# A change to a kernel

A Trainium2 kernel in raw Bass. Each change is traced through the code before it is run; then its result is given, and at the end why.

## The inputs

From the reference program:

~~~python
D_MODEL = 1024
BATCH = 1
SEQ = 2048
DEPTH = 1
DEC_BATCH = 1
DEC_SEQ = 64
PAST_LEN = 512
CHUNK = 64
D_MIX = D_MODEL
D_SSD = D_MIX // 2
P_SSD = 64
H_SSD = D_SSD // P_SSD
G_SSD = 2
HG_SSD = H_SSD // G_SSD
N_STATE = 64
CONV_W = 4
D_CONV = D_SSD + 2 * G_SSD * N_STATE
D_ATT = D_MIX - D_SSD
HD_ATT = 64
H_ATT = D_ATT // HD_ATT
Q_BLOCK = 128
D_IN = D_SSD + D_CONV + H_SSD + 3 * D_ATT + H_ATT
N_EGROUPS = 4
EXPERTS_PER_GROUP = 4
N_EXPERTS = N_EGROUPS * EXPERTS_PER_GROUP
TOP_K = 2
D_EXPERT = D_MODEL // 2
MOE_BLOCK = 256
EPS = 1e-6
NEG_BIG = -1e30
kernel_name = 'hymba_ssd_fox_hmoe_stream_step'
~~~

The reference program's inputs, by name, type and shape:

~~~text
x_prompt: float32 [1, 2048, 1024]
x_sample: float32 [1, 64, 1024]
c_prompt: float32 [1, 1024]
c_sample: float32 [1, 1024]
cache_k: float32 [1, 1, 512, 8, 64]
cache_v: float32 [1, 1, 512, 8, 64]
cache_logf: float32 [1, 1, 512, 8]
state_conv: float32 [1, 1, 3, 768]
state_ssm: float32 [1, 1, 8, 64, 64]
norm1_w: float32 [1, 1024]
w_ada: float32 [1, 1024, 6144]
b_ada: float32 [1, 6144]
w_in: float32 [1, 1024, 2832]
conv_w: float32 [1, 4, 768]
conv_b: float32 [1, 768]
dt_bias: float32 [1, 8]
a_log: float32 [1, 8]
d_skip: float32 [1, 8]
ssd_norm_w: float32 [1, 512]
f_bias: float32 [1, 8]
attn_norm_w: float32 [1, 512]
w_out: float32 [1, 1024, 1024]
norm2_w: float32 [1, 1024]
w_rg: float32 [1, 1024, 4]
b_rg: float32 [1, 4]
w_re: float32 [1, 4, 1024, 4]
b_re: float32 [1, 4, 4]
w_gate: float32 [1, 16, 1024, 512]
w_up: float32 [1, 16, 1024, 512]
w_down: float32 [1, 16, 512, 1024]
final_norm_w: float32 [1024]
w_ada_f: float32 [1024, 2048]
b_ada_f: float32 [2048]
~~~

## The kernel

This version passes the check below. Parts that the changes do not touch are left out, as marked.

~~~python
from contextlib import ExitStack
import concourse.bass as bass
from concourse import mybir
F32 = mybir.dt.float32
F32R = mybir.dt.float32r
I32 = mybir.dt.int32
U32 = mybir.dt.uint32
ACT = mybir.ActivationFunctionType
ALU = mybir.AluOpType
AX = mybir.AxisListType
P = 128
D = 1024
KD = D // P
SEQ = 2048
DEC = 64
PAST = 512
NT_P = SEQ // P
NT = NT_P + 1
NT_K = NT + PAST // P
TP = NT * P
TK = NT_K * P
H = 8
HD = 64
NST = 64
# ... lines 25 to 34 left out
NE = 16
# ... lines 36 to 39 left out
R = NE + NG
NBLK = 48
NTAB = NBLK + 3
# ... lines 43 to 50 left out
    def sem(name):
        handles.append(nc.alloc_semaphore(prefix + name))
        return handles[-1]
# ... lines 54 to 91 left out
def modulation(nc, c, a, staged):
    CH = MOD_CH
    NFIRST = 4
    with ExitStack() as ctx:
# ... lines 96 to 102 left out
        sem = stage_semaphores(nc, ctx, "m_")
# ... lines 104 to 107 left out
        ps = [ctx.enter_context(nc.psum_tensor(f"mod_ps{i}", [P, 512], F32)) for i in range(4)]
        wsrc = a["w_ada"][0].rearrange("(k p) n -> p k n", p=P)
        row = lambda x: x.rearrange("(j p) -> j p", p=P)
# ... lines 111 to 120 left out
        def _(pool):
            for at, name in ((0, "dt_bias"), (H, "f_bias"), (2 * H, "a_log"), (3 * H, "d_skip")):
                pool.dma_start(c.params[:, at:at + H], a[name].broadcast_to([P, H])).then_inc(params_loaded, 16)
            pool.dma_start(c.b_router[:, 0:NG], a["b_rg"].broadcast_to([P, NG])).then_inc(params_loaded, 16)
            pool.dma_start(c.b_router[:, NG:R], a["b_re"].rearrange("a g e -> a (g e)").broadcast_to([P, NE])).then_inc(params_loaded, 16)
            pool.wait_ge(params_loaded, 96)
        @block.scalar
        def _(act):
            act.dma_start(crow[0:8, :], row(a["c_prompt"][0])).then_inc(small_loaded, 16)
            act.dma_start(crow[8:16, :], row(a["c_sample"][0])).then_inc(small_loaded, 16)
            for at, src in ((V_BADA, a["b_ada"][0]), (V_BADA + 48, a["b_ada_f"]), (V_N1, a["norm1_w"][0]),
                            (V_N2, a["norm2_w"][0]), (V_NF, a["final_norm_w"]), (V_SSDW, a["ssd_norm_w"][0]),
                            (V_ATTW, a["attn_norm_w"][0]), (V_CB, a["conv_b"][0])):
                n = src.shape[0] // P
                act.dma_start(vrow[at:at + n, :], row(src)).then_inc(small_loaded, 16)
# ... lines 136 to 174 left out
class StagedWeights:
    RING = 3
# ... lines 177 to 182 left out
    def load(self, sp, k):
        if k >= self.RING:
            sp.wait_ge(self.split, k - self.RING + 1)
        for lo, hi, src in self.chunks[k]:
            sp.dma_start(self.stage[:, k % self.RING, lo:hi], src).then_inc(self.loaded[k % self.RING], 16)
# ... lines 188 to 198 left out
def ssd_weights(nc, ctx, a):
    rows = lambda k, lo, hi: a["w_in"][0][k * P:(k + 1) * P, lo:hi]
    chunks = [[(0, H, rows(k, CA, CA + H)), (H, DTF, rows(k, C_F, C_F + H)), (DTF, WA, rows(k, 0, CA))] for k in range(KD)]
    return chunks, [ctx.enter_context(nc.sbuf_tensor(n, [P, KD, WA], F32R)) for n in ("wa_hi", "wa_lo")]
def ssd_branch(nc, c, a, weights, staged, qkv_weights):
    GW = WA // 3
    with ExitStack() as ctx:
        sb = lambda n, s, d=F32: ctx.enter_context(nc.sbuf_tensor(n, s, d))
        sem = stage_semaphores(nc, ctx, "a_")
# ... lines 208 to 249 left out
        def _(sp):
# ... lines 251 to 299 left out
            with nc.allow_non_contiguous_dma(reason="three rows"):
# ... lines 301 to 305 left out
            for pair, tile in ((0, 0), (1, 2)):
                qkv_weights.load_h(sp, c, pair, tile, qh_loaded)
# ... lines 308 to 320 left out
        def _(pe):
# ... lines 322 to 393 left out
            def ssm_out(tiles):
                pe.wait_ge(st_ready, tiles + 1)
                pe.wait_ge(y_ready, tiles + 1)
                for g in range(2):
                    for j in range(2):
                        at = (2 * g + j) * P
                        last = pe.transpose(p_y[:, at:at + P], state[:, at:at + P], c.ident[:])
# ... lines 401 to 417 left out
        def _(act):
# ... lines 419 to 426 left out
            def modulate(i, group, first=False):
# ... lines 428 to 432 left out
                if not first:
# ... lines 434 to 502 left out
            modulate(-1, 0, first=True)
# ... lines 504 to 528 left out
        def _(dve):
# ... lines 530 to 532 left out
            def normalize(i, first=False):
                dve.wait_ge(rs_ready, i + 2)
                if not first:
                    dve.wait_ge(xT_done, i + 1)
                dve.tensor_scalar(xn[:], x[:], st[:, 3:4], None, ALU.mult).then_inc(xn_ready, 1)
            def modulate(i, group, first=False):
                dve.wait_ge(xT_done, i + 2)
                if not first:
# ... lines 541 to 549 left out
            def step(i, nxt=True, front=True, back=True, group=0):
                if nxt and not back:
                    mean_square(i)
                if back:
# ... lines 554 to 556 left out
                    for t in range(CW - 1):
                        for q in range(NC):
                            w = c.vcol[:, V_CW + NC * t + q:V_CW + NC * t + q + 1]
                            src = xraw[:, q, t:t + P]
                            ins = dve.scalar_tensor_tensor(out=conv[:, q, :], in0=src, scalar=w, in1=conv[:, q, :], op0=ALU.mult, op1=ALU.add)
# ... lines 562 to 591 left out
                if front:
# ... lines 593 to 614 left out
                    rows = slice(0, P)
                    if isinstance(i, int) and i == LAST:
                        dve.memset(dt[DEC:P, :], 0.0)
                        dve.memset(dA[DEC:P, :], 0.0)
                        rows = slice(0, DEC)
                    dve.tensor_copy(dt[rows, :], t(0)[rows, 0:H])
                    dve.tensor_tensor(dA[rows, :], t(0)[rows, 0:H], c.neg_a[rows, :], ALU.mult).then_inc(dt_ready, 1)
                if nxt:
                    modulate(i, group)
                if back:
                    for part, (src, done) in enumerate(((p_y, yo_done), (p_xs, yd_done))):
                        dve.wait_ge(done, i)
                        if part == 0:
                            dve.wait_ge(y_stored, i * 16)
                            dve.tensor_tensor(heads(y[:]), heads(src[:]), wide(e_out[:, 0:H]), ALU.mult).then_inc(y_step, 1)
                        else:
                            dve.tensor_tensor(y[:], y[:], src[:], ALU.add).then_inc(y_step, 1)
# ... lines 632 to 637 left out
                    for g in range(2):
                        rows = slice(g * NST, (g + 1) * NST)
                        last = dve.tensor_copy(cdl[rows, :], e_out[rows, H + 4 * g:H + 4 * g + 4])
                    last.then_inc(st_step, 1)
                    dve.wait_ge(st_step, i * 2 - 1)
                    for g in range(2):
                        rows = slice(g * NST, (g + 1) * NST)
                        sv = state[rows, g * 256:(g + 1) * 256].rearrange("p (h d) -> p h d", d=HD)
                        last = dve.tensor_tensor(sv, sv, cdl[rows, :].unsqueeze(2).to_broadcast([NST, 4, HD]), ALU.mult)
# ... lines 647 to 649 left out
                    for g in range(2):
                        rows = slice(g * NST, (g + 1) * NST)
                        sv = state[rows, g * 256:(g + 1) * 256]
                        last = dve.tensor_tensor(sv, sv, p_s[rows, g * 256:(g + 1) * 256], ALU.add)
# ... lines 654 to 659 left out
            normalize(-1, first=True)
            for k in range(2):
                staged.take_lo(dve, k)
            modulate(-1, 0, first=True)
# ... lines 664 to 675 left out
            for g in range(2):
                rows = slice(g * NST, (g + 1) * NST)
                last = dve.tensor_copy(state[rows, g * 256:(g + 1) * 256], p_xs[rows, 0:256])
# ... lines 679 to 682 left out
class QkvWeights:
# ... lines 684 to 703 left out
    def load_h(self, sp, c, pair, tile, done, tiles=2):
        for dst, src in ((self.h_hi, c.h_hi), (self.h_lo, c.h_lo)):
            sp.dma_start(dst[:, pair, 0:tiles].bitcast(F32).rearrange("p t k m -> p t (k m)"),
                         src[tile:tile + tiles].rearrange("t p d -> p t d")).then_inc(done, 16)
def qkv_projection(nc, c, a, weights):
    CH = MOD_CH
    NCH = SEQ // 512
    RING, NB = 4, 3
# ... lines 712 to 715 left out
    for n in range(NCH + 1):
# ... lines 717 to 720 left out
        tiles += [dict(n=n, tile=4 * n + t, pair=PAIRS[n][t // 2], slot=t % 2) for t in ORDER[n]]
# ... lines 722 to 725 left out
    for n, pair, tile, count in ((0, 0, 4, 2), (0, 1, 8, 2), (1, 2, 10, 2), (1, 0, 12, 2), (2, 1, 14, 2), (2, 2, 16, 1)):
        last = max(x for x, t in enumerate(tiles) if t["n"] == n and t["pair"] == pair)
        refill[last] = (pair, tile, count)
# ... lines 729 to 731 left out
    acts = [(what, n) for n in range(4, 16) for what in ("first", "second", "turn")] + [("rows", 0)]
# ... lines 733 to 751 left out
    with ExitStack() as ctx:
        sb = lambda n, s, d=F32: ctx.enter_context(nc.sbuf_tensor("b_" + n, s, d))
        sem = stage_semaphores(nc, ctx, "b_")
# ... lines 755 to 763 left out
        p_mod = ctx.enter_context(nc.psum_tensor("b_pmod", [P, 512], F32))
# ... lines 765 to 790 left out
        def _(sp):
# ... lines 792 to 798 left out
            def store_unit(u):
# ... lines 800 to 802 left out
                for t, dq, dk in ((hi, c.q_hi, c.k_hi), (lo, c.q_lo, c.k_lo)):
                    src = t[:, u % RING, 0:w].bitcast(F32)
                    if un["kind"] == "cache":
                        tok = slice(TP + un["t"] * P, TP + (un["t"] + 1) * P)
                        sp.dma_start(dk[:, tok].rearrange("(j p) t -> p j t", p=P), src.rearrange("p (j t) -> p j t", t=P)).then_inc(unit_stored[u % RING], 16)
                    else:
                        j = un["j"]
                        dst = (dq if j < 4 else dk)[(j % 4) * P:(j % 4 + 1) * P, un["n"] * 512:un["n"] * 512 + w]
                        sp.dma_start(dst, src).then_inc(unit_stored[u % RING], 16)
# ... lines 812 to 822 left out
            for what, n in program():
                if what == "unit":
                    store_unit(n)
                elif what == "v":
                    if n in refill:
                        pair, tile, count = refill[n]
                        sp.wait_ge(v_done, n + 1)
                        weights.load_h(sp, c, pair, tile, h_loaded[pair], count)
# ... lines 831 to 838 left out
                elif what == "rows":
# ... lines 840 to 849 left out
        def _(pool):
            pool.wait_ge(f_stored, 32 * len(sums))
            for n in range(4, 16):
                src, at = (wsrc, n) if n < 12 else (wfsrc, n - 12)
                for half in range(2):
# ... lines 855 to 857 left out
                    pool.dma_start(wa[:, half], src[:, 4 * half:4 * half + 4, at * CH:(at + 1) * CH]).then_inc(wada_loaded[half], 16)
        @block.tensor
        def _(pe):
            seen = set()
            def unit(u):
                un = units[u]
                if un["kind"] == "cache":
# ... lines 865 to 868 left out
                    src = (k_rows, v)[t // 2]
                    for j in range(4):
                        last = pe.transpose(p_k[t % 2][:, j * P:(j + 1) * P], src[:, t % 2, j * P:(j + 1) * P], c.ident[:])
# ... lines 872 to 875 left out
                for pair in pairs:
                    if arrived[n, pair] and (n, pair) not in seen:
                        pe.wait_ge(h_loaded[pair], 32 * arrived[n, pair])
                    seen.add((n, pair))
# ... lines 880 to 894 left out
            def times_v(x):
# ... lines 896 to 898 left out
                for k in range(KD):
                    last = product3(pe, p_v[x % 2][:], h_hi[:, t["pair"], t["slot"], k, :], h_lo[:, t["pair"], t["slot"], k, :],
                                    w_hi[:, k, 8 * P:], weights.lo(k)[:, 8 * P:], k == 0, k == KD - 1)
                last.then_inc(v_done, 1)
            def turn_k(x):
# ... lines 904 to 909 left out
                at = (tiles[x]["tile"] % 4) * P
                for j in range(4):
                    last = pe.transpose(p_k[x % 2][:, j * P:(j + 1) * P], k32[:, j, at:at + P], c.ident[:])
                last.then_inc(kr_done, 1)
            for what, n in program():
# ... lines 915 to 920 left out
                elif what in ("first", "second"):
                    half = 0 if what == "first" else 1
# ... lines 923 to 942 left out
                elif what == "rows":
# ... lines 944 to 946 left out
        def _(act):
            def unit(u):
                w = width(u)
                un = units[u]
                src = bank_of(u)[:, 0:w]
# ... lines 952 to 954 left out
                if un["kind"] == "k":
# ... lines 956 to 960 left out
                    act.activation(k32[:, un["j"] - 4, 0:w], src, ACT.Copy).then_inc(k32_ready, 1)
                act.activation(hi[:, u % RING, 0:w], src, ACT.Copy, scale=HD ** -0.5 if un["kind"] == "q" else 1.0).then_inc(hi_ready, 1)
# ... lines 963 to 986 left out
        def _(dve):
# ... lines 988 to 993 left out
            for what, n in program():
                if what == "cache_f":
                    dve.wait_ge(cl_turned, 1)
                elif what == "sum":
                    lo_, hi_ = sums[n]
                    w = hi_ - lo_
                    src = p_mod[0:H, 0:PAST] if lo_ == TP else F[:, lo_:hi_]
                    init = 0.0 if lo_ in (0, TP) else F[:, TK - 1:TK] if lo_ == SEQ else F[:, lo_ - 1:lo_]
                    ones = f_ones if n == 0 else both[0:H, 0:w]
                    dve.tensor_tensor_scan(F[:, lo_:hi_], ones, src, init, ALU.mult, ALU.add).then_inc(summed, 1)
# ... lines 1004 to 1032 left out
                elif what == "rows":
                    dve.wait_ge(row_T, 1)
                    dve.tensor_copy(both[:, 0:P], p_mod[:, 0:P]).then_inc(row_out, 1)
def attention(nc, c, a, out_weights):
# ... lines 1037 to 1039 left out
    RING = 12
# ... lines 1041 to 1044 left out
    for h in range(H):
        for ch in chunks:
            ci = len(rounds)
            first_unit, first_piece, first_step, first_item = len(units), len(pieces), len(steps), len(items)
            for tile, k0, n, diag in ch:
                ps = range(len(pieces), len(pieces) + (n + 3) // 4)
                for x in ps:
                    at = 4 * (x - ps[0])
                    pieces.append(dict(unit=len(units), slot=x - ps[0], at=at, nk=min(4, n - at), last=x == ps[-1]))
# ... lines 1054 to 1075 left out
    first = [x for x in todo if chunk_of[x] < 1]
    spread = range(first[-1] + 1, rounds[NC_H]["pieces"][0])
# ... lines 1078 to 1081 left out
    def program():
        rows_given, group = 0, -1
        for x in first:
            yield "piece", x
        last_piece = first[-1]
        for i in range(len(items)):
            for x in sorted(piece_at[i]):
                while rows_given < chunk_of[x] - 1:
                    yield "row", rows_given
# ... lines 1091 to 1093 left out
            while rows_given < len(rounds) and row_from[rows_given] <= i and rounds[rows_given]["pieces"][-1] <= last_piece:
                yield "row", rows_given
                rows_given += 1
            while rows_given <= items[i]["chunk"]:
                yield "row", rows_given
# ... lines 1099 to 1112 left out
    with ExitStack() as ctx:
        sb = lambda n, s, d=F32: ctx.enter_context(nc.sbuf_tensor("c_" + n, s, d))
        sem = stage_semaphores(nc, ctx, "c_")
# ... lines 1116 to 1125 left out
        p_m = [ctx.enter_context(nc.psum_tensor(f"c_pm{i}", [P, 512], F32)) for i in range(2)]
# ... lines 1127 to 1142 left out
        NARROW = 4 * P
# ... lines 1144 to 1147 left out
        def _(sp):
            raw = lambda t: t.bitcast(F32)
            def load_max(h, q, k, done):
                s = h % 2
                rows = slice(h * HD, (h + 1) * HD)
                for dst, src in ((raw(q2[0:HD, s, q]), c.q_hi[rows, q]),
                                 (raw(km[0:HD, s, k]), c.k_hi[rows, k]), (raw(km[HD:, s, k]), c.f_k[h][:, k])):
                    sp.dma_start(dst, src).then_inc(done, 16)
            def load(h, q, k, tiles, done, past=True):
                s = h % 2
                rows = slice(h * HD, (h + 1) * HD)
                for dst, src in ((raw(q1[0:HD, s, q]), c.q_hi[rows, q]), (raw(q1[HD:P, s, q]), c.q_lo[rows, q]),
                                 (raw(k1[0:HD, s, k]), c.k_hi[rows, k]), (raw(k1[HD:P, s, k]), c.k_hi[rows, k]),
                                 (raw(k2[0:HD, s, k]), c.k_lo[rows, k]),
                                 (vv[:, s, tiles, :], c.v[tiles, :, rows].rearrange("t p d -> p t d"))):
                    sp.dma_start(dst, src).then_inc(done, 16)
                if past:
# ... lines 1165 to 1172 left out
            load(0, some, some, slice(0, 4), narrow_loaded, past=False)
# ... lines 1174 to 1189 left out
        def _(pool):
            first, rest = slice(0, NARROW), lambda t: slice(NARROW, t.shape[2])
            pool.memset(k2[HD:, 0, first].bitcast(F32), 0.0).then_inc(pool_consts, 1)
            pool.wait_ge(pool_consts, 1)
            pool.memset(k2[ROW:ROW + 1, 0, first].bitcast(F32), 1.0).then_inc(pool_consts, 1)
# ... lines 1195 to 1214 left out
        def _(pe):
            started = set()
            def piece(x):
                pc = pieces[x]
                u = units[pc["unit"]]
                h, s, d, w = u["h"], u["h"] % 2, u["diag"] - pc["at"], pc["nk"]
# ... lines 1221 to 1230 left out
                kc = slice(u["k0"] + pc["at"] * P, u["k0"] + (pc["at"] + w) * P)
# ... lines 1232 to 1240 left out
            def row(ci):
                w = rounds[ci]["n"] * P
                wait(pe, dg_ready, ci)
                p_x_free()
                emptied[:] = [row_ready, ci]
                pe.matmul(p_x[:, 0:w], ones_r[:], dg[:, ci % 2].rearrange("p j t -> p (j t)")[:, 0:w], start=True, stop=True).then_inc(row_done, 1)
# ... lines 1247 to 1297 left out
            for what, n in program():
                if what == "piece":
                    piece(n)
                elif what == "row":
                    row(n)
# ... lines 1303 to 1311 left out
        def _(act):
# ... lines 1313 to 1316 left out
            for what, n in program():
# ... lines 1318 to 1325 left out
                elif what == "times_v" and items[n]["last"]:
# ... lines 1327 to 1330 left out
                    first = P if rounds[ci]["tile0"] == 0 else 0
                    act.activation(odd[:, ci % 2, first:w], p_o[ci % 2][HD:, first:w], ACT.Copy).then_inc(odd_out, 1)
# ... lines 1333 to 1338 left out
        def _(dve):
            def reduce(x):
# ... lines 1341 to 1348 left out
                src = p_m[x % 2][:, 0:pc["nk"] * P]
                if many == 1:
                    dve.tensor_reduce(nm[:, ci % 2, j:j + 1], src, AX.X, ALU.max, negate=True).then_inc(mx_done, 1)
                else:
                    dve.tensor_reduce(mx[:, u % 2, pc["slot"]:pc["slot"] + 1], src, AX.X, ALU.max).then_inc(mx_done, 1)
# ... lines 1354 to 1371 left out
            for what, n in program():
                if what == "piece":
                    reduce(n)
                elif what == "row":
# ... lines 1376 to 1379 left out
                elif what == "times_v" and items[n]["last"]:
                    ci = items[n]["chunk"]
                    w = rounds[ci]["n"] * P
                    first = P if rounds[ci]["tile0"] == 0 else 0
                    wait(dve, odd_out, ci)
                    wait(dve, or_T, ci - 2)
                    if first:
                        dve.tensor_copy(ot[0:HD, ci % 2, 0:first], p_o[ci % 2][0:HD, 0:first])
                    dve.tensor_tensor(ot[0:HD, ci % 2, first:w], p_o[ci % 2][0:HD, first:w], odd[:, ci % 2, first:w], ALU.add).then_inc(ot_out, 1)
# ... lines 1389 to 1416 left out
def output_projection(nc, c, a, out_weights, weights, router):
    with ExitStack() as ctx:
        sb = lambda n, s, d=F32: ctx.enter_context(nc.sbuf_tensor("d_" + n, s, d))
        sem = stage_semaphores(nc, ctx, "d_")
# ... lines 1421 to 1425 left out
        rows = sb("rows", [P, 2, 3, D])
        x, x2, h2 = sb("x", [P, 2, D]), sb("x2", [P, D]), sb("h2", [P, D])
        hT, lgT, fold = sb("hT", [P, KD, P]), sb("lgT", [P, P]), sb("fold", [P, R])
        p_m = ctx.enter_context(nc.psum_tensor("d_pm", [P, 1024], F32))
# ... lines 1430 to 1446 left out
        LASTB = len(Router.BATCHES) - 1
        FIRST = [b + 1 for _, b in Router.BATCHES]
# ... lines 1449 to 1456 left out
        def is_tile(i):
            return not isinstance(i, int) or 0 <= i < NT
# ... lines 1459 to 1462 left out
        def _(sp):
# ... lines 1464 to 1473 left out
            def step(t, s, pair):
                if isinstance(t, int) and t == -2:
                    return
                if is_tile(t + 2):
                    load_mix(t + 2)
                if is_tile(t + 1):
                    load_x(t + 1, 1 - s)
                if t == -1:
                    for g in range(2):
                        for r, m in enumerate((M_G1, M_SC2, M_SH2)):
                            sp.dma_start(rows[:, g, r, :], mod_row(c, g, m)).then_inc(small_loaded, 16)
                if t == 0:
                    sp.wait_ge(iotas, 1)
                    sp.dma_start(c.slot_tok.rearrange("(p b) o -> p (b o)", p=P), empty[:].rearrange("p b o -> p (b o)")).then_inc(zeroed, 16)
# ... lines 1488 to 1490 left out
                if is_tile(t - 1):
# ... lines 1492 to 1502 left out
        def _(pool):
# ... lines 1504 to 1511 left out
            pool.wait_ge(scattered, 32 * Router.BATCHES[LASTB][0])
        @block.tensor
        def _(pe):
# ... lines 1515 to 1550 left out
            def step(t, s, pair):
                if is_tile(t + 1):
# ... lines 1553 to 1555 left out
                if is_tile(t):
# ... lines 1557 to 1559 left out
                if is_tile(t - 2):
# ... lines 1561 to 1566 left out
                if is_tile(t):
# ... lines 1568 to 1571 left out
                if is_tile(t - 2):
                    turn_logits(t - 2)
                if is_tile(t - 1):
# ... lines 1575 to 1579 left out
        def _(act):
# ... lines 1581 to 1610 left out
            def step(t, s, pair):
                if is_tile(t - 1):
# ... lines 1613 to 1618 left out
                if is_tile(t - 2):
                    act.wait_ge(hT_done, t - 1)
                    act.activation(hT[:, 0:4, :], p_t[:, 0:512].rearrange("p (k t) -> p k t", t=P), ACT.Copy).then_inc(hT_act, 1)
                if is_tile(t + 1):
                    weigh(t + 1)
                if is_tile(t - 1):
                    root2(t - 1)
                if is_tile(t + 1):
                    round_m(t + 1, 1 - s)
                if is_tile(t + 2):
                    scale(t + 2)
                if is_tile(t - 2):
# ... lines 1631 to 1644 left out
        def _(dve):
# ... lines 1646 to 1661 left out
            def norm2(i):
                group = 1 if isinstance(i, int) and i == LAST else 0
                dve.wait_ge(rs2, i + 1)
                wait(dve, h2_stored, i * 16)
                wait(dve, hT_done, i)
                dve.scalar_tensor_tensor(out=h2[:], in0=x2[:], scalar=st[:, 11:12], in1=rows[:, group, 1, :], op0=ALU.mult, op1=ALU.mult).then_inc(h2_scaled, 1)
                dve.wait_ge(h2_scaled, i + 1)
                dve.tensor_tensor(h2[:], h2[:], rows[:, group, 2, :], ALU.add).then_inc(h2_ready, 1)
            def normalize(i):
                dve.wait_ge(ssq, i + 1)
                dve.tensor_scalar(st[:, 2:4], st[:, 0:2], 1.0 / DS, EPS, ALU.mult, ALU.add).then_inc(ms, 1)
                dve.wait_ge(rs, i + 1)
                wait(dve, mT_done, i)
                for half in range(2):
                    cols = slice(half * DS, (half + 1) * DS)
                    last = dve.tensor_scalar(mixn[:, cols], mix[:, cols], st[:, 6 + half:7 + half], None, ALU.mult)
                last.then_inc(mixn_ready, 1)
            def residual(i, s, pair):
                group = 1 if isinstance(i, int) and i == LAST else 0
                wait(dve, x2_stored, i * 16)
                for half in range(2):
                    cols = slice(half * 512, (half + 1) * 512)
                    dve.wait_ge(prod_done, i * 2 + 1 + half)
                    dve.tensor_tensor(x2[:, cols], p_o[:, cols], rows[:, group, 0, cols], ALU.mult).then_inc(gated, 1)
                dve.wait_ge(gated, i * 2 + 2)
                dve.wait_ge(x_loaded[s], pair * 16 + 16)
                dve.tensor_tensor(x2[:], x2[:], x[:, s, :], ALU.add).then_inc(x2_ready, 1)
            def step(t, s, pair):
                if isinstance(t, int) and t == LAST - 1:
                    dve.wait_ge(x2_ready, LAST - 1)
                    dve.memset(x[DEC:P, 0, :], 0.0).then_inc(x_zeroed, 1)
                if is_tile(t - 2):
                    dve.wait_ge(hT_done, t - 1)
                    dve.tensor_copy(hT[:, 4:8, :], p_t[:, 512:1024].rearrange("p (k t) -> p k t", t=P)).then_inc(hT_dve, 1)
                if is_tile(t - 1):
                    dve.wait_ge(ssq2, t)
                    dve.tensor_scalar(st[:, 9:10], st[:, 8:9], 1.0 / D, EPS, ALU.mult, ALU.add).then_inc(ms2, 1)
                if is_tile(t + 1):
                    weigh(t + 1, 1 - s)
                if is_tile(t - 1):
                    norm2(t - 1)
                if is_tile(t + 2):
                    normalize(t + 2)
                if t in (-2, -1):
                    for half in (t + 2,):
                        cols = slice(half * 512, (half + 1) * 512)
                        for k in range(KD):
                            dve.wait_ge(rounded, half * KD + k + 1)
                            dve.tensor_tensor(w_lo[:, k, cols], out_weights.raw[:, k, cols], w_hi[:, k, cols].bitcast(F32), ALU.subtract).then_inc(split, 1)
                if isinstance(t, int) and t == 0:
                    dve.wait_ge(small_loaded, 16 * 6)
                for b in range(LASTB):
# ... lines 1714 to 1721 stand in the diff
                        dve.wait_ge(gap_ready, b + 1)
# ... lines 1723 to 1728 stand in the diff
                for b in range(LASTB + 1):
                    if t == FIRST[b]:
                        dve.wait_ge(lg_ready, Router.BATCHES[b][1])
                        router.subtract(dve, then, c, b, sub_ready)
                        dve.wait_ge(sub_ready, b + 1)
                        router.choose(dve, then, c, b, oh_ready)
                        dve.wait_ge(oh_ready, b + 1)
            dve.memset(empty[:], 0).then_inc(empty_set, 1)
            dve.memset(router.base[:, 0, :], 0.0)
            dve.tensor_reduce(fold[:], c.ident[:].rearrange("p (q r) -> p r q", q=4)[:, 0:R, :], AX.X, ALU.add).then_inc(fold_ready, 1)
            steps(step)(dve)
            dve.wait_ge(counted, LASTB + 1)
            dve.tensor_copy(router.both_counts(counts, LASTB), router.both_counts(p_lt, LASTB)).then_inc(counts_out, 1)
            dve.wait_ge(e_ready, LASTB + 1)
            dve.wait_ge(gap_ready, LASTB + 1)
            router.weigh(dve, then, c, LASTB)
            dve.wait_ge(counts_out, LASTB + 1)
# ... lines 1746 to 1752 stand in the diff
        w = max(b - a for a, b in self.BATCHES)
        self.io4, self.io16, self.reg = sb("io4", [P, NG]), sb("io16", [P, NE]), sb("reg", [P, NE])
        self.tok = sb("tok", [P, NT, 2, 4], I32)
        self.g4, self.e4, self.goh, self.mk = (sb(n, [P, w, NG]) for n in ("g4", "e4", "goh", "mk"))
        self.v = sb("v", [P, 10, w])
        self.ml, self.t16, self.oh1, self.oh2, self.oh, self.slot = (sb(n, [P, w, NE]) for n in ("ml", "t16", "oh1", "oh2", "oh", "slot"))
        self.base = sb("base", [P, NT + 1, NE])
        self.d, self.place, self.placed = sb("d", [P, w, 2]), sb("place", [P, w, 2], I32), sb("placed", [P, w, 2])
    def iotas(self, nc, pool):
        nc.gpsimd.iota(self.io4[:], pattern=[[1, NG]], base=0, channel_multiplier=0, allow_small_or_imprecise_dtypes=True)
        nc.gpsimd.iota(self.io16[:], pattern=[[1, NE]], base=0, channel_multiplier=0, allow_small_or_imprecise_dtypes=True)
        nc.gpsimd.iota(self.reg[:], pattern=[[NT * P, NE]], base=0, channel_multiplier=0, allow_small_or_imprecise_dtypes=True)
        nc.gpsimd.iota(self.tok[:, :, :, 0], pattern=[[P, NT], [0, 2]], base=0, channel_multiplier=1)
        nc.gpsimd.iota(self.tok[:, :, :, 1], pattern=[[P, NT], [0, 2]], base=0, channel_multiplier=1)
        nc.gpsimd.iota(self.tok[:, 0:NT_P, :, 3], pattern=[[0, NT_P], [0, 2]], base=M_G2 // 8, channel_multiplier=0)
        return nc.gpsimd.iota(self.tok[:, NT_P:, :, 3], pattern=[[0, 1], [0, 2]], base=8 + M_G2 // 8, channel_multiplier=0)
    def parts(self, c, batch):
        a, b = self.BATCHES[batch]
        lg = c.logits[:].rearrange("p (t r) -> p t r", r=R)[:, a:b, :]
        short = lambda t: t[:, 0:b - a]
        return lg[:, :, 0:NG], lg[:, :, NG:], short, lambda s: self.v[:, s, 0:b - a]
    def subtract(self, dve, then, c, batch, done):
        gl, el, short, col = self.parts(c, batch)
        n = gl.shape[1]
        then(dve.tensor_reduce(col(0), gl, AX.X, ALU.max))
        dve.tensor_tensor(short(self.g4), gl, col(0).unsqueeze(2).to_broadcast([P, n, NG]), ALU.subtract).then_inc(done, 1)
    def group_exp(self, act, c, batch, done):
        gl, el, short, col = self.parts(c, batch)
        act.activation(short(self.e4), short(self.g4), ACT.Exp).then_inc(done, 1)
    def choose(self, dve, then, c, batch, done):
        gl, el, short, col = self.parts(c, batch)
        n = gl.shape[1]
        ml, t16, oh1, oh2, goh, mk = map(short, (self.ml, self.t16, self.oh1, self.oh2, self.goh, self.mk))
        over = lambda t, w: t.unsqueeze(2).to_broadcast([P, n, w])
        def first_max(oh_out, val, mx, tmp, iota, width, low):
            then(dve.tensor_tensor(tmp, val, over(mx, width), ALU.is_equal))
            then(dve.scalar_tensor_tensor(out=tmp, in0=tmp, scalar=-float(width), in1=iota[:].unsqueeze(1).to_broadcast([P, n, width]),
                                          op0=ALU.mult, op1=ALU.add))
            then(dve.tensor_reduce(low, tmp, AX.X, ALU.min))
            then(dve.tensor_tensor(oh_out, tmp, over(low, width), ALU.is_equal))
        first_max(goh, gl, col(0), mk, self.io4, NG, col(3))
        then(dve.tensor_scalar(mk, goh, self.BIG, -self.BIG, ALU.mult, ALU.add))
        four = lambda t: t.rearrange("p t (g e) -> p t g e", e=4)
        wide = lambda t: t.unsqueeze(3).to_broadcast([P, n, NG, 4])
        pick = (lambda t, x: t[:, x]) if n < NG else (lambda t, x: t[:, :, x])
        for x in range(min(n, NG)):
            then(dve.tensor_tensor(pick(four(ml), x), pick(four(el), x), pick(wide(goh), x), ALU.mult))
        for x in range(min(n, NG)):
            then(dve.tensor_tensor(pick(four(ml), x), pick(four(ml), x), pick(wide(mk), x), ALU.add))
        then(dve.tensor_reduce(col(3), ml, AX.X, ALU.max))
        first_max(oh1, ml, col(3), t16, self.io16, NE, col(8))
        then(dve.scalar_tensor_tensor(out=ml, in0=oh1, scalar=-3.0 * self.BIG, in1=ml, op0=ALU.mult, op1=ALU.add))
        then(dve.tensor_reduce(col(4), ml, AX.X, ALU.max))
        first_max(oh2, ml, col(4), t16, self.io16, NE, col(8))
        if self.BATCHES[batch][1] == NT:
# ... lines 1808 to 1814 left out
    def count(self, pe, c, batch, p_cnt, done):
        a, b = self.BATCHES[batch]
        n = (b - a) * NE
# ... lines 1818 to 1820 left out
    def both_counts(self, t, batch):
        a, b = self.BATCHES[batch]
        return t[:].rearrange("p (x n) -> p x n", x=2)[:, :, 0:(b - a) * NE]
    def weigh(self, dve, then, c, batch):
        a, b = self.BATCHES[batch]
# ... lines 1826 to 1834 left out
    def place_rows(self, dve, then, c, batch, counts, done):
        a, b = self.BATCHES[batch]
        gl, el, short, col = self.parts(c, batch)
        n = b - a
        rank = counts[:, 0:n * NE].rearrange("p (t e) -> p t e", e=NE)
        tot = counts[:, 256:256 + n * NE].rearrange("p (t e) -> p t e", e=NE)
# ... lines 1841 to 1844 left out
        then(dve.tensor_tensor(slot, slot, self.reg[:].unsqueeze(1).to_broadcast([P, n, NE]), ALU.add))
# ... lines 1846 to 1849 left out
        then(dve.tensor_scalar(place, place, 7, None, ALU.arith_shift_right))
        then(dve.tensor_copy(placed, place))
        then(dve.scalar_tensor_tensor(out=d, in0=placed, scalar=-float(P), in1=d, op0=ALU.mult, op1=ALU.add))
        dve.scalar_tensor_tensor(out=c.dest[:].rearrange("p (t k) -> p t k", k=2)[:, a:b, :], in0=d, scalar=float(NREG + 1), in1=placed,
                                 op0=ALU.mult, op1=ALU.add).then_inc(done, 1)
    def scatter(self, nc, pool, c, batch, done):
        for t in range(*self.BATCHES[batch]):
            n = P if t < NT_P else DEC
            for k in range(2):
                nc.gpsimd.indirect_dma_start(
                    out=c.slot_tok, out_offset=bass.IndirectOffsetOnAxis(ap=c.dest[0:n, 2 * t + k:2 * t + k + 1], axis=0),
                    in_=self.tok[0:n, t, k, :], in_offset=None).then_inc(done, 16)
class ExpertWeights:
    def __init__(self, nc, ctx, a):
        sb = lambda n, k, f: ctx.enter_context(nc.sbuf_tensor("x_raw_" + n, [P, k, f], F32))
        self.early = (sb("g", KD, FE), a["w_gate"][0], KD), (sb("u", KD, FE), a["w_up"][0], KD)
    def load_early(self, sp, part, done):
        for raw, src, n in self.early[part // 2:part // 2 + 1]:
            for q in (part % 2,):
                sp.dma_start(raw[:, half_of(n, q), :], src[0:1].rearrange("o (k p) f -> p (o k) f", p=P)[:, half_of(n, q), :]).then_inc(done, 16)
    def complete(self, nc, ctx, a):
        sb = lambda n, k, f, d: ctx.enter_context(nc.sbuf_tensor("x_" + n, [P, k, f], d))
        halves = lambda n, k, f: (sb(n + "_hi", k, f, F32R), sb(n + "_lo", k, f, F32R))
        (g, g_src, _), (u, u_src, _) = self.early
        self.gate, self.up = (g, *halves("g", KD, FE), g_src, KD), (u, *halves("u", KD, FE), u_src, KD)
        self.down = (sb("raw_d", FE // P, D, F32), *halves("d", FE // P, D), a["w_down"][0], FE // P)
def half_of(n, q):
    return slice(q * n // 2, (q + 1) * n // 2)
def experts(nc, c, a, weights, router):
    KF = FE // P
    with ExitStack() as ctx:
        sb = lambda n, s, d=F32: ctx.enter_context(nc.sbuf_tensor("x_" + n, s, d))
        sem = stage_semaphores(nc, ctx, "e_")
        (raw_g, g_hi, g_lo, _, _), (raw_u, u_hi, u_lo, _, _), (raw_d, d_hi, d_lo, _, _) = weights.gate, weights.up, weights.down
        src, dst, wg = sb("src", [P, 1], I32), sb("dst", [P, 1], I32), sb("wg", [P, 2], I32)
        rows, gate2 = sb("rows", [P, D]), sb("gate2", [P, D])
        x_hi, x_lo = sb("x_hi", [P, KD, P], F32R), sb("x_lo", [P, KD, P], F32R)
        sg, hm = sb("sg", [P, FE]), sb("hm", [P, FE])
        m_hi, m_lo = sb("m_hi", [P, KF, P], F32R), sb("m_lo", [P, KF, P], F32R)
        out = sb("out", [P, D])
        ps = lambda n, w: ctx.enter_context(nc.psum_tensor("x_" + n, [P, w], F32))
        p_g, p_u, p_x, p_m, p_d = ps("pg", FE), ps("pu", FE), ps("px", D), ps("pm", FE), ps("pd", D)
        p_xv, p_mv = p_x[:].rearrange("p (k t) -> p k t", t=P), p_m[:].rearrange("p (k t) -> p k t", t=P)
        (src_ready, gathered, x_turned, x_rounded, x_split, g_done, u_done, silu_done, hm_ready, hm_turned, hm_rounded,
         hm_split, d_done, out_taken, gate2_loaded, stored, g_rounded, u_rounded, d_rounded, g_split, u_split, d_split, gather_go, dst_ready, wg_ready, down_ready,
         out_free) = map(sem, (
            "src_ready", "gathered", "x_turned", "x_rounded", "x_split", "g_done", "u_done", "silu_done", "hm_ready",
            "hm_turned", "hm_rounded", "hm_split", "d_done", "out_taken", "gate2_loaded", "stored", "g_rounded", "u_rounded",
            "d_rounded", "g_split", "u_split", "d_split", "gather_go", "dst_ready", "wg_ready", "down_ready",
            "out_free"))
# ... lines 1900 to 1909 stand in the diff
            one(0, True)
            with eng.Fori(1, NE - 1) as e:
                one(e, True)
            one(NE - 1, False)
        def first_block(eng, e):
            return eng.value_load(c.table[0:1, bass.ds(e, 1)], min_val=0, max_val=NBLK - 1)
        def last_block(eng, e):
            return eng.value_load(c.table[0:1, bass.ds(e + NE, 1)], min_val=0, max_val=NBLK - 1)
        def after_last(eng):
            return eng.value_load(c.table[0:1, 2 * NE + 1:2 * NE + 2], min_val=NE, max_val=NBLK)
        @block.sync
        def _(sp):
            def load(e):
                for raw, src, n, loaded, split in ((raw_g, a["w_gate"][0], KD, g_loaded, g_split),
                                                   (raw_u, a["w_up"][0], KD, u_loaded, u_split),
                                                   (raw_d, a["w_down"][0], KF, d_loaded, d_split)):
                    w = src[bass.ds(e, 1)].rearrange("o (k p) f -> p (o k) f", p=P)
                    for q in range(2):
                        ks = slice(q * n // 2, (q + 1) * n // 2)
                        sp.wait_ge(split, e * 2 - 1 + q)
                        sp.dma_start(raw[:, ks, :], w[:, ks, :]).then_inc(loaded[q], 16)
            for q in range(2):
                ks = half_of(KF, q)
                sp.dma_start(raw_d[:, ks, :], a["w_down"][0][0:1].rearrange("o (k p) f -> p (o k) f", p=P)[:, ks, :]).then_inc(d_loaded[q], 16)
            for g in range(2):
                for r, m in enumerate((M_SCF, M_SHF)):
                    sp.dma_start(c.last_rows[:, g, r, :], mod_row(c, g, m)).then_inc(rows_loaded, 16)
            for loaded in (g_loaded, u_loaded):
                for q in range(2):
                    sp.sem_inc(loaded[q], 16)
            with sp.Fori(1, NE) as e:
                load(e)
            sp.wait_ge(rows_loaded, 64)
        @block.gpsimd
        def _(pool):
            def row(n):
                return bass.ds(pool.value_load(c.block_row[0:1, bass.ds(n, 1)], min_val=0, max_val=NREG), 1)
            def gather(n, first=False):
                if not first:
# ... lines 1949 to 1955 stand in the diff
                                             in_offset=bass.IndirectOffsetOnAxis(ap=src[:, 0:1], axis=0)).then_inc(gathered, 16)
            def load_gates(n, first=False):
                if not first:
                    pool.wait_ge(out_taken, n * 2 + 2)
                    pool.sem_inc(gather_go, 1)
                pool.tensor_copy(wg[:].unsqueeze(1), c.slots[:, row(n * 1), 2:4]).then_inc(wg_ready, 1)
                pool.wait_ge(wg_ready, n + 1)
                pool.sem_inc(gather_go, 1)
                nc.gpsimd.indirect_dma_start(out=gate2[:], out_offset=None, in_=c.mod_dram.rearrange("(r j) p -> r (j p)", j=KD),
                                             in_offset=bass.IndirectOffsetOnAxis(ap=wg[:, 1:2], axis=0)).then_inc(gate2_loaded, 16)
            def scatter(n, first=False):
                if not first:
                    pool.wait_ge(stored, n * 16)
                    pool.sem_inc(gather_go, 1)
                pool.tensor_copy(dst[:], c.slots[:, row(n * 1), 1]).then_inc(dst_ready, 1)
                pool.wait_ge(dst_ready, n + 1)
                pool.wait_ge(out_taken, n * 2 + 4)
                pool.sem_inc(gather_go, 1)
                nc.gpsimd.indirect_dma_start(out=c.x2, out_offset=bass.IndirectOffsetOnAxis(ap=dst[:, 0:1], axis=0),
                                             in_=out[:], in_offset=None, compute_op=ALU.add).then_inc(stored, 16)
# ... lines 1976 to 1987 stand in the diff
            scatter(0, first=True)
            load_gates(1)
            with pool.Fori(2, total) as n:
                gather(n + 1)
                scatter(n - 1)
                load_gates(n)
            scatter(blocks)
            pool.wait_ge(stored, blocks * 16 + 16)
            pool.wait_ge(gathered, blocks * 16 + 32)
            pool.sem_inc(gather_go, 1)
        @block.tensor
        def _(pe):
            def turn(n, half, first=False):
                if half == 0:
                    pe.wait_ge(gathered, n * 16 + 16)
                if not first:
                    pe.wait_ge(x_split, n * 2 - 1 + half)
                for k in range(4 * half, 4 * half + 4):
                    last = pe.transpose(p_x[:, k * P:(k + 1) * P], rows[:, k * P:(k + 1) * P], c.ident[:])
                last.then_inc(x_turned, 1)
            def first_products(n, e, which):
                hi, lo, out_, split, done, free = ((g_hi, g_lo, p_g, g_split, g_done, silu_done),
                                                   (u_hi, u_lo, p_u, u_split, u_done, hm_ready))[which]
                pe.wait_ge(split, e * 2 + 2)
                pe.wait_ge(free, n + 1)
                for k in range(KD):
                    if k % 4 == 0:
                        pe.wait_ge(x_split, n * 2 + 1 + k // 4)
                    last = product3(pe, out_[:], x_hi[:, k, :], x_lo[:, k, :], hi[:, k, :], lo[:, k, :], k == 0, k == KD - 1)
                last.then_inc(done, 1)
            def turn_hm(n):
                pe.wait_ge(hm_ready, n + 1)
                pe.wait_ge(hm_split, n + 1)
                for k in range(KF):
                    last = pe.transpose(p_m[:, k * P:(k + 1) * P], hm[:, k * P:(k + 1) * P], c.ident[:])
                last.then_inc(hm_turned, 1)
            def down(n):
                pe.wait_ge(hm_split, n + 2)
                pe.wait_ge(down_ready, n + 1)
                for half in range(2):
                    cols = slice(half * 512, half * 512 + 512)
                    pe.wait_ge(out_taken, n * 2 + 1 + half)
                    for k in range(KF):
                        last = product3(pe, p_d[:, cols], m_hi[:, k, :], m_lo[:, k, :], d_hi[:, k, cols], d_lo[:, k, cols], k == 0, k == KF - 1)
                    last.then_inc(d_done, 1)
            def one_block(n, e):
                first_products(n, e, 0)
                turn_hm(n)
                first_products(n, e, 1)
                turn(n + 1, 0)
# ... lines 2038 to 2046 left out
            turn(0, 0, first=True)
            turn(0, 1, first=True)
# ... lines 2049 to 2097 left out
        def _(dve):
            dve.sem_inc(hm_split, 1)
            dve.sem_inc(out_taken, 2)
            def make_tables():
# ... lines 2102 to 2112 left out
                then(dve.tensor_tensor_scan(pend, c.ones[:, 0:NE], nb, 0.0, ALU.mult, ALU.add))
                then(dve.tensor_tensor(pst, pend, nb, ALU.subtract))
                then(dve.tensor_scalar(spare, nb, -1.0, float(NT), ALU.mult, ALU.add))
                then(dve.tensor_copy(c.table[:, 0:NE], pst[0:1, :]))
                then(dve.tensor_scalar(nb, pend, -1.0, None, ALU.add))
                then(dve.tensor_copy(c.table[:, NE:2 * NE], nb[0:1, :]))
                then(dve.tensor_scalar(nb, pend, 1.0, None, ALU.add))
                then(dve.tensor_copy(c.table[:, 2 * NE:2 * NE + 1], nb[0:1, NE - 1:NE]))
                then(dve.tensor_copy(c.table[:, 2 * NE + 1:2 * NE + 2], pend[0:1, NE - 1:NE]))
                dve.wait_ge(numbered, 1)
                then(dve.tensor_tensor(past, at.unsqueeze(2).to_broadcast([1, NTAB, NE]), pend[0:1, :].unsqueeze(1).to_broadcast([1, NTAB, NE]), ALU.is_ge))
                then(dve.tensor_tensor(past, past, spare[0:1, :].unsqueeze(1).to_broadcast([1, NTAB, NE]), ALU.mult))
                then(dve.tensor_reduce(skip, past, AX.X, ALU.add))
                then(dve.tensor_tensor(at, at, skip, ALU.add))
                then(dve.tensor_scalar(at, at, float(NREG), None, ALU.min))
                then(dve.memset(at[:, 0:1], float(NREG)))
                dve.tensor_copy(c.block_row[:], at).then_inc(tables_ready, 1)
# ... lines 2130 to 2141 left out
            def take_out(n):
                dve.wait_ge(dst_ready, n + 1)
                dve.wait_ge(gate2_loaded, n * 16 + 16)
                for half in range(2):
                    cols = slice(half * 512, half * 512 + 512)
                    dve.wait_ge(d_done, n * 2 + 1 + half)
                    dve.scalar_tensor_tensor(out=out[:, cols], in0=p_d[:, cols], scalar=wg[:, 0:1].bitcast(F32), in1=gate2[:, cols],
# ... lines 2149 to 2183 left out
def final(nc, c, a):
    RING, RING_OUT = 8, 4
    with ExitStack() as ctx:
        sb = lambda n, s, d=F32: ctx.enter_context(nc.sbuf_tensor("z_" + n, s, d))
        sem = stage_semaphores(nc, ctx, "z_")
# ... lines 2189 to 2253 left out
def build(nc, a):
    c = Shared()
    with ExitStack() as ctx:
# ... lines 2257 to 2294 left out
        c.slot_tok, c.slots = dram("slot_tok", [(NREG + 1) * P, 4], I32), sb("slots", [P, NREG + 1, 4], I32)
        c.logits = sb("logits", [P, NT * R])
        c.dest, c.weight = sb("dest", [P, NT * 2], U32), sb("weight", [P, NT * 2])
        c.table, c.block_row = sb("table", [1, 2 * NE + 2], I32), sb("block_row", [1, NTAB], I32)
# ... lines 2299 to 2332 left out
~~~

## The check

Each version is built for the chip and then run in the instruction-level simulator with its race detector on. The run must end, and the outputs must be finite and agree with the reference within bounds. A version can fail by a data race, a semaphore race, a deadlock, NaN or inf, wrong values, a read of memory that it has not written, or a refusal by the build. The simulator fills memory that was never written with NaN and refuses most reads of bytes that still belong to an earlier tile.

## Change 1, to the kernel above

~~~diff
--- before.py
+++ after.py
@@ -1714,8 +1714,6 @@
                     if t == FIRST[b] + 1:
                         dve.wait_ge(counted, b + 1)
                         dve.tensor_copy(router.both_counts(counts, b), router.both_counts(p_lt, b)).then_inc(counts_out, 1)
-                if is_tile(t):
-                    residual(t, s, pair)
                 for b in range(LASTB):
                     if t == FIRST[b] + 1:
                         dve.wait_ge(e_ready, b + 1)
@@ -1723,6 +1721,8 @@
                         router.weigh(dve, then, c, b)
                         dve.wait_ge(counts_out, b + 1)
                         router.place_rows(dve, then, c, b, counts, dest_ready)
+                if is_tile(t):
+                    residual(t, s, pair)
                 if is_tile(t - 2):
                     dve.wait_ge(lgT_done, t - 1)
                     dve.tensor_tensor(c.logits[:, bass.ds(t * R - 2 * R, R)], p_lt[:, 0:R], c.b_router[:], ALU.add).then_inc(lg_ready, 1)
@@ -1746,7 +1746,7 @@
             router.place_rows(dve, then, c, LASTB, counts, dest_ready)
 NREG = NE * NT
 class Router:
-    BATCHES = ((0, 6), (6, 11), (11, 15), (15, NT))
+    BATCHES = ((0, 6), (6, 10), (10, 14), (14, NT))
     BIG = 1e30
     def __init__(self, nc, ctx):
         sb = lambda n, s, d=F32: ctx.enter_context(nc.sbuf_tensor("r_" + n, s, d))
@@ -1900,10 +1900,11 @@
         LASTB = len(Router.BATCHES) - 1
         (table_step, numbered, tables_ready, scattered, slots_loaded, rows_loaded) = map(sem, (
             "table_step", "numbered", "tables_ready", "scattered", "slots_loaded", "rows_loaded"))
+        first_slots_loaded = sem("first_slots_loaded")
         matrices = ((raw_g, g_hi, g_lo, KD), (raw_u, u_hi, u_lo, KD), (raw_d, d_hi, d_lo, KF))
         small = lambda n: out[:, 16 * n:16 * n + NE]
         nb, nbi, pend, pst, spare = small(0), small(1).bitcast(I32), small(2), small(3), small(4)
-        at, skip, past = out[0:1, 128:128 + NTAB], out[0:1, 256:256 + NTAB], rows[0:1, 0:NTAB * NE].rearrange("p (b e) -> p b e", e=NE)
+        at, skip, past = out[0:1, 128:128 + NTAB], out[0:1, 256:256 + NTAB], gate2[0:1, 0:NTAB * NE].rearrange("p (b e) -> p b e", e=NE)
         g_loaded, u_loaded, d_loaded = ([sem(f"{w}_loaded{q}") for q in range(2)] for w in "gud")
         block = ctx.enter_context(nc.Block())
         def for_experts(eng, one):
@@ -1949,7 +1950,7 @@
                     pool.wait_ge(x_turned, n * 2)
                     pool.wait_ge(gathered, n * 16)
                     pool.sem_inc(gather_go, 1)
-                pool.tensor_copy(src[:], c.slots[:, row(n * 1 + 1), 0]).then_inc(src_ready, 1)
+                pool.tensor_copy(src[:], c.slots[:, slice(0, 1) if first else row(n * 1 + 1), 0]).then_inc(src_ready, 1)
                 pool.wait_ge(src_ready, n + 1)
                 pool.sem_inc(gather_go, 1)
                 nc.gpsimd.indirect_dma_start(out=rows[:], out_offset=None, in_=c.h2,
@@ -1976,12 +1977,15 @@
             nc.gpsimd.iota(at, pattern=[[1, NTAB]], base=-1, channel_multiplier=0, allow_small_or_imprecise_dtypes=True).then_inc(numbered, 1)
             router.scatter(nc, pool, c, LASTB, scattered)
             pool.wait_ge(scattered, 32 * (NT - Router.BATCHES[LASTB][0]))
-            pool.dma_start(c.slots[:].rearrange("p b o -> p (b o)"), c.slot_tok.rearrange("(p b) o -> p (b o)", p=P)).then_inc(slots_loaded, 16)
+            slot_rows = c.slot_tok.rearrange("(p b) o -> p b o", p=P)
+            pool.dma_start(c.slots[:, 0:1, :], slot_rows[:, 0:1, :]).then_inc(first_slots_loaded, 16)
+            pool.dma_start(c.slots[:, 1:, :].rearrange("p b o -> p (b o)"), slot_rows[:, 1:, :].rearrange("p b o -> p (b o)")).then_inc(slots_loaded, 16)
+            pool.wait_ge(first_slots_loaded, 16)
+            gather(0, first=True)
             pool.wait_ge(slots_loaded, 16)
             pool.wait_ge(tables_ready, 1)
             total = pool.value_load(c.table[0:1, 2 * NE:2 * NE + 1], min_val=NE, max_val=NBLK + 1)
             blocks = after_last(pool)
-            gather(0, first=True)
             load_gates(0, first=True)
             gather(1)
             gather(2)
~~~

### Trace

1. The hunks in order.
- `output_projection`, DVE `step`: `residual(t, s, pair)` moves below the e_ready, gap_ready and counts_out block with `router.weigh` and `place_rows`.
- `Router.BATCHES`: (6,11),(11,15),(15,17) become (6,10),(10,14),(14,17).
- `experts`: new semaphore `first_slots_loaded`; `past` moves from `rows` to `gate2`.
- `gather`: with `first`, the source is slot column 0, not `row(1)`.
- Pool: the slots load is split in two, and gather(0) moves ahead of the slots_loaded and tables_ready waits.

2. Residual move. At t=8 (FIRST[0]+1), DVE waits for `counted`, copies counts, then waits e_ready and gap_ready, and only then runs residual(8). Could a producer of those need residual(8)? The printed ACT step t handles tiles t-1, t-2, t+1 and t+2; x2 of tile t-1 came from the previous DVE step. Residual's `gated` for tile t has its printed ACT consumer work one step later. The counts copy already waited on PE before residual. The placement of the Exp and gap instructions on ACT is left out (1613-1618), and so is most of the PE body; no printed line closes a cycle. As to memory, place_rows writes router tiles and `c.dest`; residual writes x2 and reads p_o, rows and x. They are disjoint, and `dest_ready` is still incremented by the last op of place_rows.

3. Batches. FIRST becomes 7, 11, 15, 18 and placement steps 8, 12, 16, with the last batch after the steps. At t=11, `lg_ready` must reach 10: the logits of tile t-2=9 are added just before in that step, giving 10. At t=15, tile 13 gives 14. At t=18, tile 16 gives 17. Placement of batch b at FIRST[b]+1 precedes choose of b+1 (8<11, 12<15, 16<18), so the shared `oh`, `v` and `slot` are not overwritten early. At t=16 DVE copies counts from `p_lt` before the logits add for tile 14, as at the other counting steps. Whether `steps` peels 11, 12, 15 and 16 as integers is in left-out lines (1449-1456); the comparison uses FIRST itself.

4. Widths. The largest batch is still 6, so tiles keep their size. Counts hold 4*16=64 columns, then 3*16=48, below the 256 offset of `tot`. For n=4 `pick` gives `t[:, :, x]`, x in 0..3; for n=3 it gives `t[:, x]`, x in 0..2, covering all three tiles. The tail zeroing in `choose` is left out (1808-1814), so its index for a three-tile batch cannot be traced.

5. Scatter counts. The earlier stage waits `scattered` 32*14=448. The experts stage scatters tiles 14 to 16, six DMAs of 16 = 96, and waits 32*(17-14)=96. They agree, so slot_tok is complete before either slots load.

6. Does gather(0) really want column 0? `at` starts at -1, so at[1]=0, plus skip for experts whose `pend` is at most 0. If expert 0 had no blocks, row(1) would be 17 instead. `after_last` bounds the block total below by NE=16, and `for_experts` runs each expert's body once; NBLK=48 equals 33+15. This fits at least one block per expert, although the line forming `nb` is left out. Then skip is 0 and block_row[1]=0, the same column.

7. Split load. slot_rows is [P,273,4]; the first DMA moves [P,1,4], the second 272*4=1088 contiguous elements per partition. Last dims are contiguous and shapes match. The first read, `c.slots[:, 0:1, 0]`, follows `wait_ge(first_slots_loaded, 16)`, that semaphore's only DMA. The second DMA writes columns 1 and up, disjoint from it. Separate semaphores avoid the shared-count hazard that the Trainium skill's DMA page describes for two DMAs in flight. Register-based `row` reads come after slots_loaded reaches 16.

8. Early gather against make_tables. gather(0) writes `rows` while DVE may still build tables; `past` was there, and is now `gate2[0:1, 0:816]`, which fits 1024 columns. gate2's first DMA write is load_gates(0), after `wait_ge(tables_ready, 1)`, which the final table copy increments; `then` orders the chain ahead of it. `at` and the small tables stay in `out`, untouched by the gather. The conflict closes.

9. Pool and PE progress. gather(0) needs only the slots DMA and `src_ready` 1, incremented by its own copy; nothing waits on tables. `numbered` is incremented earlier, so DVE proceeds. PE's turn(0) may start sooner, but on p_x and rows only. `gathered` still reaches 16 before gather(1), and gather_go increments keep their Pool order.

10. No printed line fails. The riskiest access is the early write of `rows`, closed by `past` in `gate2` and tables_ready before load_gates(0). Remaining doubt rests on left-out peeling, the tail mask and the ACT order. The forecast is a pass.

Verdict before the run: it passes the check (chance of passing: 77 in 100).

### Result

The version passed the check. It also gave the right result on a Trainium2 chip.

## Why change 1 passed

A near version failed with a data race:

~~~text
RaceCondition: Single-core race (core 0)
WRITE(x_rows) without proper synchronization with prior op READ(x_rows) which is DVE instruction #2377, but this WRITE is only synchronized with DVE instructions through #2359. The current op is SDMA packets on SWDGE queue 0 (qPoolDynamic) engines 0,1,2,3,4,5,6,7,8,9,10,11,12,13,14,15 (#66 on engine 0).
Prior Instruction I-17164 : DVE TensorReduce wait:S[e_table_step]>=16 out=[dt.float32@x_out_set+256:[[1024, 1], [1, 51]]] in=[dt.float32@x_rows_set:[[1024, 1], [16, 51], [1, 16]]] op=AluOpType.add axis=AxisListType.X  update:S[e_table_step]++1
[cut]
~~~

From that version to this one:

~~~diff
--- before.py
+++ after.py
@@ -1905,5 +1905,5 @@
         small = lambda n: out[:, 16 * n:16 * n + NE]
         nb, nbi, pend, pst, spare = small(0), small(1).bitcast(I32), small(2), small(3), small(4)
-        at, skip, past = out[0:1, 128:128 + NTAB], out[0:1, 256:256 + NTAB], rows[0:1, 0:NTAB * NE].rearrange("p (b e) -> p b e", e=NE)
+        at, skip, past = out[0:1, 128:128 + NTAB], out[0:1, 256:256 + NTAB], gate2[0:1, 0:NTAB * NE].rearrange("p (b e) -> p b e", e=NE)
         g_loaded, u_loaded, d_loaded = ([sem(f"{w}_loaded{q}") for q in range(2)] for w in "gud")
         block = ctx.enter_context(nc.Block())
~~~

The riskiest move is issuing `gather(0, first=True)` before `pool.wait_ge(tables_ready, 1)`. That indirect DMA writes `rows` while DVE may still be in `make_tables`, whose `past` scratch lay in `rows[0:1, 0:NTAB * NE]`. Before the change, the `tables_ready` wait ordered every use of `past` ahead of the gather. The early gather waits only on `first_slots_loaded` and its own `src_ready`, and neither follows the table chain.

The line that keeps it right puts `past` in `gate2[0:1, 0:NTAB * NE]`. The first printed DMA into `gate2` is in `load_gates(0, first=True)`, still after the `tables_ready` wait, which the last table copy `dve.tensor_copy(c.block_row[:], at)` increments.

The near version differs only in that line. Its message names a `WRITE(x_rows)` by a qPoolDynamic DMA against a DVE TensorReduce, I-17164, reading `x_rows_set` as 51 by 16 and writing `x_out_set+256`: that is `dve.tensor_reduce(skip, past, AX.X, ALU.add)`. The DMA is gather(0): every other printed gather into `rows` follows the tables wait. The deciding rule comes from the code and the message: a buffer's new early writer must be ordered after its last reader, or the reader must use other bytes.

The trace in hindsight. Step 8 decided it: it found the `past`/`rows` overlap, the move to `gate2` and the `tables_ready` wait before the first `gate2` DMA. Its 816 columns recount as 51*16. One sentence of step 2 does not hold: no printed ACT line waits on `gated`, whose only printed wait is DVE's own `dve.wait_ge(gated, i * 2 + 2)` in `residual`. Step 7's 272*4=1088 and step 5's 448 and 96 agree with the code. Step 6 rested on the unprinted line forming `nb`, inferring at least one block per expert from bounds; step 3 left the peeling in `steps` open, step 4 the tail lines of `choose`, step 2 the ACT and PE order. The pass settles these doubts for the inputs run; the chip result was also right.

To carry over. When a DMA is moved ahead of a wait, check every scratch view that aliases its destination, and find the wait that still orders the new home's first writer after the scratch's last read.
